# A change to a kernel

A Trainium2 kernel in Tile for eight cores. Each change is traced through the code before it is run; then its result is given, and at the end why.

## The inputs

From the reference program:

~~~python
D_MODEL = 1024
BATCH = 1
SEQ = 1024
DEPTH = 2
HEAD_DIM = 64
N_MIX_HEADS = D_MODEL // HEAD_DIM
HEADS_A = (3 * N_MIX_HEADS) // 8
HEADS_B = (3 * N_MIX_HEADS) // 8
HEADS_C = N_MIX_HEADS - HEADS_A - HEADS_B
Q_LORA = D_MODEL // 4
KV_LORA = D_MODEL // 8
QK_NOPE = HEAD_DIM
QK_ROPE = HEAD_DIM // 2
V_DIM_A = HEAD_DIM
DILATED_PAIRS = ((128, 1), (512, 4), (2048, 16))
GRID_W = 64
NA_ROWS = 8
NA_COLS = 16
NA_QCOLS = 16
NA_KCOLS = 2 * NA_COLS
D_FF = 4 * D_MODEL
ROPE_THETA = 10000.0
Q_BLOCK = 128
NORM_EPS = 1e-6
NEG_INF = -1e30
COLS_A = Q_LORA + KV_LORA + QK_ROPE
COLS_B = 3 * HEADS_B * HEAD_DIM
COLS_C = 3 * HEADS_C * HEAD_DIM
IN_COLS = COLS_A + COLS_B + COLS_C
WIDTH_A = HEADS_A * V_DIM_A
WIDTH_B = HEADS_B * HEAD_DIM
WIDTH_C = HEADS_C * HEAD_DIM
MIX_WIDTH = WIDTH_A + WIDTH_B + WIDTH_C
kernel_name = "hybrid_mla_dilated_natten_encoder"
_drawn_inputs = setup_float32
def setup_float32(seed: int = 0) -> dict:
    key = jax.random.key(0)
    ks = jax.random.split(key, 16)
    def normal(k, shape, scale):
        return jax.random.normal(k, shape, dtype=jnp.float32) * scale
    def gain(k, shape):
        return 1.0 + 0.02 * jax.random.normal(k, shape, dtype=jnp.float32)
    return {
        "x": normal(ks[0], (BATCH, SEQ, D_MODEL), 1.0),
        "g_mix": gain(ks[1], (DEPTH, D_MODEL)),
        "w_in": normal(ks[2], (DEPTH, D_MODEL, IN_COLS), D_MODEL ** -0.5),
        "q_norm": gain(ks[3], (DEPTH, Q_LORA)),
        "w_uq": normal(ks[4], (DEPTH, Q_LORA, HEADS_A * (QK_NOPE + QK_ROPE)), Q_LORA ** -0.5),
        "kv_norm": gain(ks[5], (DEPTH, KV_LORA)),
        "w_ukv": normal(ks[6], (DEPTH, KV_LORA, HEADS_A * (QK_NOPE + V_DIM_A)), KV_LORA ** -0.5),
        "rpb": normal(ks[7], (DEPTH, HEADS_C, 2 * NA_ROWS - 1, 2 * NA_COLS - 1), 0.1),
        "out_norm_a": gain(ks[8], (DEPTH, WIDTH_A)),
        "out_norm_b": gain(ks[9], (DEPTH, WIDTH_B)),
        "out_norm_c": gain(ks[10], (DEPTH, WIDTH_C)),
        "w_out": normal(ks[11], (DEPTH, MIX_WIDTH, D_MODEL), MIX_WIDTH ** -0.5),
        "g_mlp": gain(ks[12], (DEPTH, D_MODEL)),
        "w_mlp_in": normal(ks[13], (DEPTH, D_MODEL, D_FF), D_MODEL ** -0.5),
        "w_mlp_out": normal(ks[14], (DEPTH, D_FF, D_MODEL), D_FF ** -0.5),
        "g_final": gain(ks[15], (D_MODEL,)),
    }
def setup_float32(seed=0):
    import zlib
    import numpy as np
    out = dict(_drawn_inputs(seed))
    spreads = {}
    factors = {'q_norm': 6.867,
     'kv_norm': 3.184,
     'out_norm_a': 5.173,
     'out_norm_b': 5.138,
     'out_norm_c': 5.828,
     'g_mlp': 3.05,
     'g_final': 2.871}
    for name, (base, spread) in spreads.items():
        noise = np.random.default_rng([zlib.crc32(name.encode()), seed]).standard_normal(out[name].shape)
        drawn = base * np.exp(spread * noise) if base else spread * noise
        out[name] = jnp.asarray(drawn.astype(out[name].dtype))
    for name, factor in factors.items():
        out[name] = (out[name] * factor).astype(out[name].dtype)
    return out
def setup_inputs():
    return {k: jnp.asarray(v).astype(jnp.bfloat16) for k, v in setup_float32(0).items()}
~~~

## The kernel

This version passes the check below. Parts that the changes do not touch are left out, as marked.

~~~python
import numpy as np
import ml_dtypes
import concourse.bass as bass
from concourse import mybir
F32 = mybir.dt.float32
F16 = mybir.dt.float16
BF = mybir.dt.bfloat16
AF = mybir.ActivationFunctionType
OP = mybir.AluOpType
AX = mybir.AxisListType
NEG = -1e30
GROUPS = [list(range(8))]
ALL = ("core_a", "core_b", "hbm")
def input_shard_spec():
    return {
        "x": (None, ALL, None),
        "w_mlp_in": (None, None, ALL),
        "w_mlp_out": (None, ALL, None),
    }
def _tables():
    t = np.arange(1024)
    cnt = np.zeros((1024, 1024))
# ... lines 23 to 44 left out
def kernel(tc, ins, outs):
# ... lines 46 to 55 left out
    def first_block(p):
        return (p + 5) // 8 + (p + 4) // 8 + (p + 3) // 8
    win_t = first_block(nc.tensor.partition_id())
    win_g = first_block(nc.gpsimd.partition_id())
    slot_v = nc.s_assert_within(9 + 2 * first_block(pid_v) - 2 * pid_v, 1, 9)
    with tc.sbuf_pool(name="const", bufs=1) as cp, tc.sbuf_pool(name="wts", bufs=1) as wp, \
            tc.sbuf_pool(name="work", bufs=1) as sp, tc.sbuf_pool(name="work2", bufs=2) as sp2, \
            tc.psum_pool(name="pbig", bufs=3) as pb, tc.psum_pool(name="psm", bufs=1) as ps, tc.psum_pool(name="pacc", bufs=1) as pacc:
        def big(dt=F32, shape=(128, 1024), name="big"):
            return pb.tile(list(shape), dt, name=name, tag="big")
        def sm(dt=F32, shape=(128, 512), name="sm"):
            return ps.tile(list(shape), dt, name=name, tag="sm")
        def acc():
            return pacc.tile([128, 512], F32, name="acc", tag="acc")
        x_bf = sp2.tile([128, 1024], BF, name="x_bf", tag="hn")
        nc.sync.dma_start(out=x_bf[:], in_=ins["x"][0])
        ident_b = cp.tile([128, 128], BF, name="ident_b")
        nc.scalar.dma_start(out=ident_b[:], in_=id_d[:, :])
        gain_bf = cp.tile([54, 128], BF, name="gain_bf")
        row = 0
        gains = {}
        for nm, n, q in (("g_mix", 8, nc.sync), ("q_norm", 2, nc.sync), ("kv_norm", 1, nc.scalar), ("out_norm_a", 3, nc.scalar), ("out_norm_b", 3, nc.scalar), ("out_norm_c", 2, nc.scalar), ("g_mlp", 8, nc.scalar)):
            gains[nm] = (row, n)
            q.dma_start(out=gain_bf[row:row + 2 * n, :], in_=ins[nm].rearrange("l (c p) -> (l c) p", p=128))
            row += 2 * n
        rpb_sb = cp.tile([60, 2, 31], BF, name="rpb_sb")
        nc.gpsimd.dma_start(out=rpb_sb[:], in_=ins["rpb"].rearrange("l h r u -> (h r) l u"))
        zz = cp.tile([64, 127], BF, name="zz")
        nc.gpsimd.dma_start(out=zz[:], in_=zz_d[:, :])
        rope_t = cp.tile([128, 288], F32, name="rope_t")
        nc.sync.dma_start(out=rope_t[:], in_=rope_d[bass.ds(pid * 128, 128), :])
        maskc = cp.tile([128, 10, 64], BF, name="maskc")
        nc.sync.dma_start(out=maskc[:], in_=mc_d[bass.ds(pid * 128, 128), :].rearrange("p (r c) -> p r c", c=64))
        W = {}
        def load_wi(l, nms, gate=None):
            wi = ins["w_in"][l]
            src = {"A": (0, 416), "Bk": (800, 384), "Bv": (1184, 384), "Bq": (416, 384),
                   "Ck": (1824, 256), "Cv": (2080, 256), "Cq": (1568, 256)}
            for nm in nms:
                if nm == "uq":
                    t = wp.tile([128, 2, 576], BF, name="w_uq")
                    ap = ins["w_uq"][l].rearrange("(c p) n -> p c n", p=128)
                elif nm == "ukv":
                    t = wp.tile([128, 1, 768], BF, name="w_ukv")
                    ap = ins["w_ukv"][l].rearrange("(c p) n -> p c n", p=128)
                else:
                    c0, n = src[nm]
                    t = wp.tile([128, 8, n], BF, name="w_" + nm)
                    ap = wi[:, c0:c0 + n].rearrange("(c p) n -> p c n", p=128)
                W[nm] = t
                touch(t[0:1, 0, 0:1], gate)
                nc.sync.dma_start(out=t[:], in_=ap)
        def touch(dst, gate):
            if gate is not None:
                nc.gpsimd.tensor_copy(dst, gate)
        def load_rest(l, gate):
            W["o"] = wp.tile([128, 8, 1024], BF, name="w_o")
            W["m1"] = wp.tile([128, 8, 512], BF, name="w_m1")
            W["m2"] = wp.tile([128, 4, 1024], BF, name="w_m2")
            for h in range(2):
                touch(W["o"][0:1, 4 * h, 0:1], gate)
                nc.sync.dma_start(out=W["o"][:, 4 * h:4 * h + 4, :], in_=ins["w_out"][l, 512 * h:512 * h + 512].rearrange("(c p) n -> p c n", p=128))
            for h in range(2):
                touch(W["m1"][0:1, 4 * h, 0:1], gate)
                nc.sync.dma_start(out=W["m1"][:, 4 * h:4 * h + 4, :], in_=ins["w_mlp_in"][l, 512 * h:512 * h + 512].rearrange("(c p) n -> p c n", p=128))
            for h in range(2):
                touch(W["m2"][0:1, 2 * h, 0:1], gate)
                nc.sync.dma_start(out=W["m2"][:, 2 * h:2 * h + 2, :], in_=ins["w_mlp_out"][l, 256 * h:256 * h + 256].rearrange("(c p) n -> p c n", p=128))
        load_wi(0, ["Bk", "Bv", "A", "ukv", "Bq", "uq"])
        mb = cp.tile([128, 1024], BF, name="mb")
        gfin = cp.tile([128, 1024], BF, name="gfin")
        ident = cp.tile([128, 128], F16, name="ident")
        nc.vector.tensor_copy(ident[:], ident_b[:])
        mhalf = cp.tile([128, 1], F32, name="mhalf")
# ... lines 130 to 132 left out
        gain = cp.tile([128, 54], F32, name="gain")
        nc.vector.tensor_copy(gain[:], gain_ps[:])
        def gcol(nm, l):
            r0, n = gains[nm]
            return gain[:, r0 + l * n:r0 + (l + 1) * n]
        x_sb = sp.tile([128, 1024], F32, name="x_sb")
        nc.gpsimd.tensor_copy(x_sb[:], x_bf[:])
        locA = sp.tile([128, 1158], F16, name="locA")
        nc.gpsimd.memset(locA[:], 1.0)
        locB = sp.tile([128, 768], F16, name="locB")
        locC = sp.tile([128, 512], F16, name="locC")
        mc = cp.tile([128, 4, 10, 64], BF, name="mc")
        rpt = cp.tile([64, 4, 10], BF, name="rpt")
        rpf = cp.tile([64, 4, 20], BF, name="rpf")
        nc.vector.memset(rpf[:], 0.0)
        def rstd_of(ss):
            r = sp2.tile([128, 1], F32, name="rs_r", bufs=3)
            t = sp2.tile([128, 1], F32, name="rs_t", bufs=3)
            nc.vector.tensor_scalar(t[:], ss, 1e-6, None, op0=OP.add)
            nc.gpsimd.tensor_tensor(r[:], t[:], mhalf[:], op=OP.pow)
            return r
        junk = sp.tile([128, 1024], BF, name="junk")
        def meansq(ap, n, acc_out, part=None):
            w = n if part is None else part
            nc.scalar.activation(junk[:, 0:w], ap, AF.Square, scale=float(n ** -0.5), accum_out=acc_out)
        def warm(n, src):
            t = acc()
            for _ in range(n):
                nc.tensor.matmul(t[:], ident_b[:], src, start=True, stop=True)
        def normed_T(src, gname, l, dst, after=None, ss=None, fill=(0, 0), anchor=None):
            if ss is None:
                ss = sp2.tile([128, 1], F32, name="ss")
# ... lines 165 to 168 left out
            hn = sp2.tile([128, 1024], F16, name="hn", tag="hn")
# ... lines 170 to 196 left out
        def rope(dst, src, nh, half, tab, eng, r=None):
            cs = rope_t[:, tab:tab + half]
            sn = rope_t[:, tab + half:tab + 2 * half]
            sm_ = rope_t[:, tab + 2 * half:tab + 3 * half]
            t1 = sp2.tile([128, nh, 2, half], F16, name="rope1", tag="rope1_%d" % (nh * half), bufs=1)
            t2 = sp2.tile([128, nh, 2, half], F16, name="rope2", tag="rope2_%d" % (nh * half), bufs=1)
            def mul(o, i, a):
                a = a.unsqueeze(1).broadcast_to([128, nh, half])
                if r is None:
                    nc.vector.tensor_tensor(o, i, a, op=OP.mult)
                else:
                    nc.vector.scalar_tensor_tensor(o, i, r, a, op0=OP.mult, op1=OP.mult)
            mul(t1[:, :, 0, :], src[:, :, 0, :], cs)
            mul(t2[:, :, 0, :], src[:, :, 1, :], sm_)
            mul(t1[:, :, 1, :], src[:, :, 1, :], cs)
            mul(t2[:, :, 1, :], src[:, :, 0, :], sn)
            eng.tensor_tensor(dst, t1[:], t2[:], op=OP.add)
        TA_Q, TA_K, TB_Q, TB_K = 0, 48, 96, 192
# ... lines 215 to 217 left out
        for l in range(2):
            hT = sp.tile([128, 8, 128], F16, name="hT", tag="hT")
            if l == 0:
                normed_T(x_bf, "g_mix", 0, hT)
            else:
                normed_T(x_sb, "g_mix", l, hT, ss=ss_next, fill=(6, 3), anchor=yr[3][:, 6:8, :])
            def proj(dst, w):
                for c in range(8):
                    nc.tensor.matmul(dst, hT[:, c, :], w[:, c, :], start=(c == 0), stop=(c == 7))
            qTA = sp.tile([128, 6, 128], F16, name="qTA")
            qTB = sp.tile([128, 3, 128], F16, name="qTB")
            qTC = sp.tile([128, 2, 128], F16, name="qTC")
            gatA = sp.tile([128, 8, 1158], F16, name="gatA", tag="gA")
            gatB = sp.tile([128, 8, 768], F16, name="gatB", tag="gB")
            gatC = sp.tile([128, 8, 512], F16, name="gatC", tag="gC")
            gatC24 = gatC[:].rearrange("p b (s f) -> p (b s) f", s=2)
            locCv = locC[:].rearrange("p (s f) -> p s f", s=2)
            def hv(ap, nh, half):
                return ap.rearrange("p (h t f) -> p h t f", h=nh, t=2)
            with tc.collective(replica_groups=GROUPS, shared_outs=[gatA[:], gatB[:], gatC[:]], sems=3) as cc:
                def gather(i, gat, loc):
                    cc.remote_dma_broadcast_einops(gat, loc[:], remote_sem=cc.sems[i], repeat="R p f -> S p R f")
                    cc.wait_inc(cc.sems[i], 16, acquire=[gat])
                def transposes(dst, src, n, w=128):
                    for j in range(n):
                        nc.tensor.transpose(dst[0:w, j, :], src[:, w * j:w * j + w], ident[:])
                pk = big()
                proj(pk[:, 0:384], W["Bk"])
                krB = sp.tile([128, 384], F16, name="krB")
# ... lines 247 to 249 left out
                nc.scalar.copy(locB[:, 384:768], pv[:, 0:384])
                pa = big()
                proj(pa[:, 0:160], W["A"][:, :, 256:416])
                can = sp.tile([128, 384], F16, name="can")
                nc.scalar.copy(can[:, 256:384], pa[:, 0:128])
                ssa = sp2.tile([128, 2], F32, name="ssa")
                meansq(pa[:, 0:128], 128, ssa[:, 1:2])
                rk = rstd_of(ssa[:, 1:2])
                krow = sp.tile([128, 6, 96], F16, name="krow")
                kpe = sp2.tile([128, 32], F16, name="kpe")
                tk = sm(F16, (128, 3, 128))
                transposes(tk, krB, 3)
                nc.vector.tensor_copy(locB[:, 0:384], tk[:].rearrange("p h q -> p (h q)"))
                gather(1, gatB[:], locB)
                if l == 0:
                    touch(mb[0:1, 0:1], locB[0:1, 0:1])
                    nc.sync.dma_start(out=mb[:], in_=mb_d[bass.ds(pid * 128, 128), :])
                    load_wi(0, ["Ck", "Cv", "Cq"], locB[0:1, 0:1])
                rope(kpe[:].rearrange("p (a t f) -> p a t f", a=1, t=2), pa[:, 128:160].rearrange("p (a t f) -> p a t f", a=1, t=2), 1, 16, TA_K, nc.vector)
                nc.vector.tensor_copy(krow[:, :, 64:96], kpe[:].unsqueeze(1).broadcast_to([128, 6, 32]))
                caT = sp.tile([128, 3, 128], F16, name="caT")
                tpa = big(F16, (128, 1, 128))
                transposes(tpa, can[:, 256:384], 1)
                nc.scalar.activation(caT[:, 2, :], tpa[:, 0, :], AF.Copy, scale=gcol("kv_norm", l))
                pq = big()
                proj(pq[:, 0:384], W["Bq"])
                kv = big()
                for t in range(2):
                    nc.tensor.matmul(kv[:, 512 * t:512 * t + 384], caT[:, 2, :], W["ukv"][:, 0, 384 * t:384 * t + 384], start=True, stop=True)
                kvv = kv[:].rearrange("p (t f) -> p t f", t=2)[:, :, 0:384].rearrange("p t (h d) -> p t h d", d=128)
                nc.vector.tensor_scalar(krow[:].rearrange("p (t h) d -> p t h d", t=2)[:, :, :, 0:64], kvv[:, :, :, 0:64], rk[:], None, op0=OP.mult)
                nc.scalar.activation(locA[:, 768:1158].rearrange("p (t h d) -> p t h d", t=2, d=65)[:, :, :, 0:64], kvv[:, :, :, 64:128], AF.Copy, scale=rk[:])
                krq = sp.tile([128, 384], F16, name="qrB")
                rope(hv(krq[:], 6, 32), hv(pq[:, 0:384], 6, 32), 6, 32, TB_Q, nc.vector)
                paq = big()
                proj(paq[:, 0:256], W["A"][:, :, 0:256])
                nc.scalar.copy(can[:, 0:256], paq[:, 0:256])
                meansq(paq[:, 0:256], 256, ssa[:, 0:1])
                tpk = sm(F16, (128, 6, 128))
                transposes(tpk, krow[:].rearrange("p h d -> p (h d)"), 6, 96)
                nc.vector.tensor_copy(locA[0:96, 0:768], tpk[0:96, :, :].rearrange("p h q -> p (h q)"))
                gather(0, gatA[:], locA)
                rq = rstd_of(ssa[:, 0:1])
                tpa = big(F16, (128, 2, 128))
                transposes(tpa, can[:, 0:256], 2)
                for j in range(2):
                    nc.scalar.activation(caT[:, j, :], tpa[:, j, :], AF.Copy, scale=gcol("q_norm", l)[:, j:j + 1])
                tq = sm(F16, (128, 3, 128))
                transposes(tq, krq, 3)
                nc.vector.tensor_copy(qTB[:], tq[:])
                krC = sp.tile([128, 256], F16, name="krC")
                pC = {}
                def keys_C1():
                    pC["k"] = sm()
                    proj(pC["k"][:, 0:256], W["Ck"])
                    pC["v"] = acc()
                    proj(pC["v"][:, 0:256], W["Cv"])
                def keys_C2():
                    nc.scalar.copy(krC[:], pC["k"][:, 0:256])
                def keys_C3():
                    nc.scalar.copy(locCv[:, :, 128:256], pC["v"][:, 0:256].rearrange("p (s f) -> p s f", s=2))
                def keys_C4():
                    tk = sm(F16, (128, 2, 128))
                    transposes(tk, krC, 2)
                    nc.vector.tensor_copy(locCv[:, :, 0:128].rearrange("p s (i f) -> p s i f", i=2), tk[:].rearrange("p i (s f) -> p s i f", s=2))
                    gather(2, gatC[:], locC)
                qrow = sp.tile([128, 6, 96], F16, name="qrow")
                qrC = sp.tile([128, 256], F16, name="qrC")
                def queries_A1():
                    rqs = sp2.tile([128, 1], F32, name="rqs")
                    nc.vector.tensor_scalar(rqs[:], rq[:], float(96 ** -0.5), None, op0=OP.mult)
                    wv = W["uq"][:].rearrange("p c (h d) -> p c h d", d=96)
                    qn = acc()
                    for c in range(2):
                        nc.tensor.matmul(qn[:, 0:384], caT[:, c, :], wv[:, c, :, 0:64], start=(c == 0), stop=(c == 1))
                    qp = sm()
                    for c in range(2):
                        nc.tensor.matmul(qp[:, 0:192], caT[:, c, :], wv[:, c, :, 64:96], start=(c == 0), stop=(c == 1))
                    nc.scalar.activation(qrow[:, :, 0:64], qn[:, 0:384].rearrange("p (h d) -> p h d", d=64), AF.Copy, scale=rqs[:])
                    rope(qrow[:, :, 64:96].rearrange("p h (t f) -> p h t f", t=2), hv(qp[:, 0:192], 6, 16), 6, 16, TA_Q, nc.vector, rq[:])
                def queries_A2():
                    tpq = sm(F16, (128, 6, 128))
                    transposes(tpq, qrow[:].rearrange("p h d -> p (h d)"), 6, 96)
                    nc.vector.tensor_copy(qTA[0:96, :, :], tpq[0:96, :, :])
                def queries_C1():
                    pq = sm()
                    proj(pq[:, 0:256], W["Cq"])
                    nc.scalar.mul(qrC[:], pq[:, 0:256], 0.125)
                def queries_C2():
                    tq = sm(F16, (128, 2, 128))
                    transposes(tq, qrC, 2)
                    nc.vector.tensor_copy(qTC[:], tq[:])
                kw = {}
                st_C = {}
                o_all = sp.tile([128, 1024], F32, name="o_all")
                mixT = sp.tile([128, 8, 128], F16, name="mixT")
                oacc = {}
                rsum = {}
                def div(nm, c0, h0, n, den):
                    d = 65 if nm == "A" else 64
                    o = oacc[nm]
                    rc = sp2.tile([128, n], F32, name="rc", tag="rc", bufs=2)
                    nc.vector.reciprocal(rc[:], den)
                    nc.vector.tensor_tensor(o_all[:, c0:c0 + 64 * n].rearrange("p (h d) -> p h d", d=64), o[:, 0:d * n].rearrange("p (h d) -> p h d", d=d)[:, :, 0:64], rc[:].unsqueeze(2).broadcast_to([128, n, 64]), op=OP.mult)
                def norm_stages(nm, c0, n):
                    st = {}
                    def f1():
                        ss = sp2.tile([128, 1], F32, name="ss")
                        meansq(o_all[:, 128 * c0:128 * (c0 + n)], 128 * n, ss[:])
                        st["r"] = rstd_of(ss[:])
                    def f2():
                        st["on"] = sp2.tile([128, 128 * n], F16, name="on", tag="on")
                        nc.vector.tensor_scalar(st["on"][:], o_all[:, 128 * c0:128 * (c0 + n)], st["r"][:], None, op0=OP.mult)
                    def f3():
                        tp = sm(F16, (128, n, 128))
                        transposes(tp, st["on"], n)
                        nc.vector.tensor_tensor(mixT[:, c0:c0 + n, :], tp[:], gcol(nm, l).unsqueeze(2).broadcast_to([128, n, 128]), op=OP.mult)
                    return [f1, f2, f3]
                def unit_A(h):
                    st = {}
                    def f0():
                        S = big()
                        for t in range(2):
                            nc.tensor.matmul(S[:, 512 * t:512 * t + 512], qTA[0:96, h, :], gatA[0:96, 4 * t:4 * t + 4, 128 * h:128 * h + 128], start=True, stop=True)
                        st["mh"] = sp2.tile([128, 1], F16, name="mh", tag="mh", bufs=4)
                        nc.vector.tensor_reduce(st["mh"][:], S[:], AX.X, OP.max, negate=True)
                    def f1():
                        mt = sm()
                        nc.tensor.matmul(mt[96:97, 0:128], st["mh"][:], ident[:], start=True, stop=True, tile_position=(0, 96))
                        nc.scalar.copy(qTA[96:97, h, :], mt[96:97, 0:128])
                    def f1b():
                        T = big()
                        Tv = T[:].rearrange("p (b q) -> p b q", b=8)
                        for j in range(8):
                            nc.tensor.matmul(Tv[:, j, :], gatA[0:97, j, 128 * h:128 * h + 128], qTA[0:97, h, :], start=(j % 4 == 0), stop=(j % 4 == 3), skip_group_check=True)
                        st["P"] = sp2.tile([128, 8, 128], F16, name="P", tag="P", bufs=4)
                        nc.scalar.activation(st["P"][:].rearrange("p b q -> p (b q)"), T[:], AF.Exp)
                    def f2():
                        if h == 0:
                            oacc["A"] = acc()
                        o = oacc["A"]
                        for j in range(8):
                            nc.tensor.matmul(o[:, 65 * h:65 * h + 65], st["P"][:, j, :], gatA[:, j, 768 + 65 * h:768 + 65 * h + 65], start=(j == 0), stop=(j == 7), skip_group_check=True)
                        if h == 5:
                            div("A", 0, 0, 6, o[:, 0:390].rearrange("p (h d) -> p h d", d=65)[:, :, 64])
                    return [f0, f1, f1b, f2] + (norm_stages("out_norm_a", 0, 3) if h == 5 else [])
                def unit_BC(nm, i):
                    st = {}
                    B = nm == "B"
                    nk, nb, nh = (1024, 8, 6) if B else (640, 5, 4)
                    qT = qTB if B else qTC
                    def f0():
                        S = [big(), big()]
                        w = nk // 2
                        for t in range(2):
                            for a in range(2):
                                lo = 64 * a
                                rhs = gatB[lo:lo + 64, 4 * t:4 * t + 4, 128 * i:128 * i + 128] if B else kw[0][lo:lo + 64, 5 * t:5 * t + 5, 64 * i:64 * i + 64]
                                nc.tensor.matmul(S[a][:, 512 * t:512 * t + w], qT[lo:lo + 64, i, :], rhs, start=True, stop=True)
                        st["s"] = []
                        for a in range(2):
                            sx = sp2.tile([128, 2, w], F32, name="sx", tag="sx", bufs=4)
                            m = sp2.tile([128, 1], F32, name="m", tag="m", bufs=6)
                            msk = (mb[:] if B else mc[:, 2 * i + a].rearrange("p r c -> p (r c)")).rearrange("p (t f) -> p t f", t=2)
                            nc.vector.tensor_tensor_reduce(out=sx[:], in0=S[a][:].rearrange("p (t f) -> p t f", t=2)[:, :, 0:w], in1=msk, scale=-1.0, scalar=3e38, op0=OP.add, op1=OP.min, accum_out=m[:])
                            st["s"].append((sx, m))
                    def f1e(between=lambda: None):
                        if i == 0:
                            rsum[nm] = sp2.tile([128, 6], F32, name="rsum", tag="rsum", bufs=2)
                        st["P"] = []
                        for a, (sx, m) in enumerate(st["s"]):
                            P = sp2.tile([128, nk], F16, name="P", tag="P", bufs=4)
                            nc.scalar.activation(P[:], sx[:].rearrange("p t f -> p (t f)"), AF.Exp, bias=m[:], scale=-1.0, accum_out=rsum[nm][:, 2 * i + a:2 * i + a + 1])
                            st["P"].append(P)
                            if a == 0:
                                between()
                    def f1t():
                        st["PT"] = []
                        for a in range(2):
                            tp = (big if a else sm)(F16, (128, 8, 128))
                            for j in range(nb):
                                nc.tensor.transpose(tp[:, j, :], st["P"][a][:, 128 * j:128 * j + 128], ident[:])
                            PT = sp2.tile([128, 8, 128], F16, name="PT", tag="PT", bufs=4)
                            (nc.scalar.copy if a and B else nc.vector.tensor_copy)(PT[:, 0:nb], tp[:, 0:nb])
                            st["PT"].append(PT)
                    def f2():
                        if i == 0:
                            oacc[nm] = acc()
                        o = oacc[nm]
                        for a, PT in enumerate(st["PT"]):
                            h = 2 * i + a
                            for j in range(nb):
                                rhs = gatB[:, j, 384 + 64 * h:384 + 64 * h + 64] if B else gatC24[:, bass.ds(2 * win_t + 2 * j + h // 2, 1), 128 + 64 * (h % 2):192 + 64 * (h % 2)]
                                nc.tensor.matmul(o[:, 64 * h:64 * h + 64], PT[:, j, :], rhs, start=(j == 0), stop=(j == nb - 1), skip_group_check=True)
                        if h == nh - 1 and B:
                            div(nm, 384, 0, nh, rsum[nm][:, 0:nh])
                    return [f0, f1e, f1t, f2]
                Bu = [unit_BC("B", i) for i in range(3)]
                Au = [unit_A(h) for h in range(6)]
                Cu = [unit_BC("C", i) for i in range(2)]
                nB = norm_stages("out_norm_b", 3, 3)
                nA = norm_stages("out_norm_a", 0, 3)
                with tc.manual_schedule(engines={mybir.EngineType.PE, mybir.EngineType.Activation, mybir.EngineType.DVE}):
                    Bu[0][0]()
                    keys_C1()
                    Bu[0][1](keys_C2)
                    keys_C3()
                    Bu[1][0]()
                    Bu[0][2]()
                    keys_C4()
                    Bu[1][1]()
                    queries_A1()
                    Bu[2][0]()
                    Bu[0][3]()
                    Bu[1][2]()
                    queries_A2()
                    Bu[2][1]()
                    Au[0][0]()
                    Bu[1][3]()
                    Bu[2][2]()
                    Au[1][0]()
                    Au[0][1]()
                    queries_C1()
                    Bu[2][3]()
                    Au[2][0]()
                    Au[1][1]()
                    Au[0][2]()
                    queries_C2()
                    nB[0]()
                    Au[3][0]()
                    Au[2][1]()
                    Au[1][2]()
                    nB[1]()
                    Au[0][3]()
                    Au[4][0]()
                    Au[3][1]()
                    Au[2][2]()
                    nB[2]()
                    Au[1][3]()
                    load_rest(l, mixT[0:1, 3, 0:1])
                    kw[0] = sp.tile([128, 10, 128], F16, name="kwin", tag="hT")
                    nc.gpsimd.tensor_copy(kw[0][:], gatC24[:, bass.ds(2 * win_g, 10), 0:128])
                    Au[5][0]()
                    Au[4][1]()
                    Au[3][2]()
                    Au[2][3]()
                    Cu[0][0]()
                    Au[5][1]()
                    Au[4][2]()
                    Au[3][3]()
                    Cu[1][0]()
                    Au[5][2]()
                    Cu[0][1]()
                    Au[4][3]()
                    Cu[1][1]()
                    Au[5][3]()
                    Cu[0][2]()
                    nA[0]()
                    Cu[1][2]()
                    Cu[0][3]()
                    nA[1]()
                    nA[2]()
                    Cu[1][3]()
                    oc = oacc["C"]
                    rc = sp2.tile([128, 4], F32, name="rc", tag="rc", bufs=2)
                    nc.vector.reciprocal(rc[:], rsum["C"][:, 0:4])
                    on = sp2.tile([128, 256], F16, name="on", tag="on")
                    nc.vector.tensor_tensor(on[:].rearrange("p (h d) -> p h d", d=64), oc[:, 0:256].rearrange("p (h d) -> p h d", d=64), rc[:].unsqueeze(2).broadcast_to([128, 4, 64]), op=OP.mult)
                    ss = sp2.tile([128, 1], F32, name="ss")
                    meansq(on[:], 256, ss[:])
                    po = big()
                    def out_ab(t):
                        for k, c in enumerate((3, 4, 5, 0, 1, 2)):
                            nc.tensor.matmul(po[:, 512 * t:512 * t + 512], mixT[:, c, :], W["o"][:, c, 512 * t:512 * t + 512], start=(k == 0), stop=(k == 5))
                    out_ab(0)
                    tp = sm(F16, (128, 2, 128))
                    transposes(tp, on, 2)
                    nc.vector.tensor_tensor(mixT[:, 6:8, :], tp[:], gcol("out_norm_c", l).unsqueeze(2).broadcast_to([128, 2, 128]), op=OP.mult)
                    rC = rstd_of(ss[:])
                    out_ab(1)
                    nc.vector.tensor_tensor(x_sb[:], x_sb[:], po[:], op=OP.add)
                    ss2 = sp2.tile([128, 2], F32, name="ss2")
                    pc = big()
                    for t in range(2):
                        for c in (6, 7):
                            nc.tensor.matmul(pc[:, 512 * t:512 * t + 512], mixT[:, c, :], W["o"][:, c, 512 * t:512 * t + 512], start=(c == 6), stop=(c == 7))
                        nc.vector.scalar_tensor_tensor(x_sb[:, 512 * t:512 * t + 512], pc[:, 512 * t:512 * t + 512], rC[:], x_sb[:, 512 * t:512 * t + 512], op0=OP.mult, op1=OP.add)
                        meansq(x_sb[:, 512 * t:512 * t + 512], 1024, ss2[:, t:t + 1], 512)
            if l == 0:
                touch(gfin[0:1, 0:1], locC[0:1, 0:1])
                nc.sync.dma_start(out=gfin[:], in_=ins["g_final"].rearrange("(o n) -> o n", o=1).broadcast_to([128, 1024]))
            ss_out = sp2.tile([128, 1], F32, name="ss")
            nc.vector.tensor_tensor(ss_out[:], ss2[:, 0:1], ss2[:, 1:2], op=OP.add)
            h2T = sp.tile([128, 8, 128], F16, name="h2T")
            hga = sp.tile([128, 4, 8, 2, 128], F16, name="hga", tag="gA")
            hg = [hga[:, t] for t in range(4)]
            yrt = [sp.tile([128, 2, 8, 256], BF, name="yr%d" % t, tag="g" + "BC"[t]) for t in range(2)]
            yr = [yrt[t // 2][:, t % 2] for t in range(4)]
            with tc.collective(replica_groups=GROUPS, shared_outs=[hga[:], yrt[0][:], yrt[1][:]], sems=8) as cc:
                def send(t):
                    cc.remote_dma_broadcast_einops(hg[t].rearrange("p r c q -> p r (c q)"), h2T[:, 2 * t:2 * t + 2, :].rearrange("p c q -> p (c q)"), remote_sem=cc.sems[t], repeat="R p f -> S p R f")
                normed_T(x_sb, "g_mlp", l, h2T, lambda t: (send(2 * t), send(2 * t + 1)), ss=ss_out, fill=(7, 0 if l == 0 else 6), anchor=mixT[:, 4:8, :])
                for t in range(4):
                    cc.wait_inc(cc.sems[t], 16, acquire=[hg[t]])
                if l == 0:
                    bias_tables(1)
                zT = sp.tile([128, 4, 1024], BF, name="zT", tag="zT")
                pz = {}
                def mm1(f, ts):
                    for t in ts:
                        for j in range(2):
                            for u in range(2):
                                nc.tensor.matmul(pz[f][:, 512 * u:512 * u + 512], W["m1"][:, 2 * t + j, 128 * f:128 * f + 128], hg[t][:, 4 * u:4 * u + 4, j, :], start=(t == 0 and j == 0), stop=(t == 3 and j == 1))
                def relu2(f):
                    for u in range(2):
                        rl = sp2.tile([128, 512], F16, name="rl", tag="P", bufs=4)
                        nc.scalar.activation(rl[:], pz[f][:, 512 * u:512 * u + 512], AF.Relu)
                        nc.vector.tensor_tensor(zT[:, f, 512 * u:512 * u + 512], rl[:], rl[:], op=OP.mult)
                for f in range(3):
                    pz[f] = big()
                for t in range(3):
                    for f in range(3):
                        mm1(f, [t])
                for f in range(3):
                    mm1(f, [3])
                    relu2(f)
                    if f == 0 and l == 0:
                        load_wi(1, ["Bk", "Bv", "A", "ukv", "Bq", "uq", "Ck", "Cv", "Cq"], zT[0:1, 0, 0:1])
                pz[3] = big()
                mm1(3, range(4))
                relu2(3)
                for t in range(4):
                    y = sp2.tile([128, 8, 256], BF, name="y", tag="sx", bufs=4)
                    for R in range(0, 8, 4):
                        py = big(F32, (128, 4, 256))
                        for k in range(4):
                            for f in range(4):
                                nc.tensor.matmul(py[:, k, :], zT[:, f, 128 * (R + k):128 * (R + k) + 128], W["m2"][:, f, 256 * t:256 * t + 256], start=(f == 0), stop=(f == 3))
                        for k in range(0, 4, 2):
                            (nc.scalar.copy if k else nc.vector.tensor_copy)(y[:, R + k:R + k + 2, :], py[:, k:k + 2, :])
                    cc.remote_dma_broadcast_einops(yr[t], y[:], remote_sem=cc.sems[4 + t], rearrange="R p S f -> S p R f")
                    cc.wait_inc(cc.sems[4 + t], 16, acquire=[yr[t]])
            ss4 = sp2.tile([128, 4], F32, name="ss4")
# ... lines 593 to 599 left out
            ss_next = sp2.tile([128, 1], F32, name="ss")
            nc.vector.tensor_reduce(ss_next[:], ss4[:], AX.X, OP.add)
        r = rstd_of(ss_next[:])
        ob = sp.tile([128, 1024], BF, name="ob", tag="zT")
        nc.vector.scalar_tensor_tensor(ob[:], x_sb[:], r[:], gfin[:], op0=OP.mult, op1=OP.mult)
        og = [sp.tile([128, 8, 512], BF, name="og%d" % t, tag="g" + "BC"[t]) for t in range(2)]
# ... lines 606 to 613 left out
~~~

## The check

Each version is built for the chip and then run in the instruction-level simulator with its race detector on. The run must end, and the outputs must be finite and agree with the reference within bounds. A version can fail by a data race, a semaphore race, a deadlock, NaN or inf, wrong values, a read of memory that it has not written, or a refusal by the build. The simulator fills memory that was never written with NaN and refuses most reads of bytes that still belong to an earlier tile. Tile gives a tile its slot at its first write; tiles of one tag take their slots in the order in which the code first writes them, while other ready work may be reordered; a deadlock over slots is found when the kernel is built. The race detector takes semaphore waits and drains, with what follows from them, as order. Queue order serves between TensorE's matmuls and transposes, except in the row-tile case below; on another engine it does not order a compute instruction's write after an earlier compute instruction's read, whatever the distance. It also counts as data races, when nothing orders them, two engines on one PSUM bank and 32-partition quadrant, reads included; two matmuls from different row tiles of one tiling mode into one bank and quadrant; and two Pool instructions in which different Q7 cores both read or both write the same 16 partitions, the cores being counted from each operand's start partition. A wait on an engine's compute instruction covers its earlier compute instructions. Most reads of SBUF or PSUM bytes last written under another tensor's name are refused, padding included.

## Change 1, to the kernel above

~~~diff
--- before.py
+++ after.py
@@ -90,7 +90,7 @@
         def load_wi(l, nms, gate=None):
             wi = ins["w_in"][l]
             src = {"A": (0, 416), "Bk": (800, 384), "Bv": (1184, 384), "Bq": (416, 384),
-                   "Ck": (1824, 256), "Cv": (2080, 256), "Cq": (1568, 256)}
+                   "Cqk": (1568, 512), "Cv": (2080, 256)}
             for nm in nms:
                 if nm == "uq":
                     t = wp.tile([128, 2, 576], BF, name="w_uq")
@@ -264,7 +264,7 @@
                 if l == 0:
                     touch(mb[0:1, 0:1], locB[0:1, 0:1])
                     nc.sync.dma_start(out=mb[:], in_=mb_d[bass.ds(pid * 128, 128), :])
-                    load_wi(0, ["Ck", "Cv", "Cq"], locB[0:1, 0:1])
+                    load_wi(0, ["Cqk", "Cv"], locB[0:1, 0:1])
                 rope(kpe[:].rearrange("p (a t f) -> p a t f", a=1, t=2), pa[:, 128:160].rearrange("p (a t f) -> p a t f", a=1, t=2), 1, 16, TA_K, nc.vector)
                 nc.vector.tensor_copy(krow[:, :, 64:96], kpe[:].unsqueeze(1).broadcast_to([128, 6, 32]))
                 caT = sp.tile([128, 3, 128], F16, name="caT")
@@ -297,24 +297,26 @@
                 tq = sm(F16, (128, 3, 128))
                 transposes(tq, krq, 3)
                 nc.vector.tensor_copy(qTB[:], tq[:])
-                krC = sp.tile([128, 256], F16, name="krC")
+                krC = sp.tile([128, 512], F16, name="krC")
                 pC = {}
                 def keys_C1():
                     pC["k"] = sm()
-                    proj(pC["k"][:, 0:256], W["Ck"])
-                    pC["v"] = acc()
-                    proj(pC["v"][:, 0:256], W["Cv"])
+                    proj(pC["k"][:], W["Cqk"])
                 def keys_C2():
-                    nc.scalar.copy(krC[:], pC["k"][:, 0:256])
+                    nc.scalar.copy(krC[:], pC["k"][:])
                 def keys_C3():
-                    nc.scalar.copy(locCv[:, :, 128:256], pC["v"][:, 0:256].rearrange("p (s f) -> p s f", s=2))
+                    pv = acc()
+                    proj(pv[:, 0:256], W["Cv"])
+                    nc.scalar.copy(locCv[:, :, 128:256], pv[:, 0:256].rearrange("p (s f) -> p s f", s=2))
                 def keys_C4():
-                    tk = sm(F16, (128, 2, 128))
-                    transposes(tk, krC, 2)
-                    nc.vector.tensor_copy(locCv[:, :, 0:128].rearrange("p s (i f) -> p s i f", i=2), tk[:].rearrange("p i (s f) -> p s i f", s=2))
+                    tk = sm(F16, (128, 4, 128))
+                    transposes(tk, krC, 4)
+                    nc.vector.tensor_copy(locCv[:, :, 0:128].rearrange("p s (i f) -> p s i f", i=2), tk[:, 2:4].rearrange("p i (s f) -> p s i f", s=2))
+                    nc.vector.tensor_scalar(qTC[:], tk[:, 0:2], 0.125, None, op0=OP.mult)
                     gather(2, gatC[:], locC)
+                    kw[0] = sp.tile([128, 10, 128], F16, name="kwin", tag="hT")
+                    nc.gpsimd.tensor_copy(kw[0][:], gatC24[:, bass.ds(2 * win_g, 10), 0:128])
                 qrow = sp.tile([128, 6, 96], F16, name="qrow")
-                qrC = sp.tile([128, 256], F16, name="qrC")
                 def queries_A1():
                     rqs = sp2.tile([128, 1], F32, name="rqs")
                     nc.vector.tensor_scalar(rqs[:], rq[:], float(96 ** -0.5), None, op0=OP.mult)
@@ -331,14 +333,6 @@
                     tpq = sm(F16, (128, 6, 128))
                     transposes(tpq, qrow[:].rearrange("p h d -> p (h d)"), 6, 96)
                     nc.vector.tensor_copy(qTA[0:96, :, :], tpq[0:96, :, :])
-                def queries_C1():
-                    pq = sm()
-                    proj(pq[:, 0:256], W["Cq"])
-                    nc.scalar.mul(qrC[:], pq[:, 0:256], 0.125)
-                def queries_C2():
-                    tq = sm(F16, (128, 2, 128))
-                    transposes(tq, qrC, 2)
-                    nc.vector.tensor_copy(qTC[:], tq[:])
                 kw = {}
                 st_C = {}
                 o_all = sp.tile([128, 1024], F32, name="o_all")
@@ -390,15 +384,13 @@
                         o = oacc["A"]
                         for j in range(8):
                             nc.tensor.matmul(o[:, 65 * h:65 * h + 65], st["P"][:, j, :], gatA[:, j, 768 + 65 * h:768 + 65 * h + 65], start=(j == 0), stop=(j == 7), skip_group_check=True)
-                        if h == 5:
-                            div("A", 0, 0, 6, o[:, 0:390].rearrange("p (h d) -> p h d", d=65)[:, :, 64])
-                    return [f0, f1, f1b, f2] + (norm_stages("out_norm_a", 0, 3) if h == 5 else [])
+                    return [f0, f1, f1b, f2] + ([])
                 def unit_BC(nm, i):
                     st = {}
                     B = nm == "B"
                     nk, nb, nh = (1024, 8, 6) if B else (640, 5, 4)
                     qT = qTB if B else qTC
-                    def f0():
+                    def f0(mid=lambda: None):
                         S = [big(), big()]
                         w = nk // 2
                         for t in range(2):
@@ -413,6 +405,8 @@
                             msk = (mb[:] if B else mc[:, 2 * i + a].rearrange("p r c -> p (r c)")).rearrange("p (t f) -> p t f", t=2)
                             nc.vector.tensor_tensor_reduce(out=sx[:], in0=S[a][:].rearrange("p (t f) -> p t f", t=2)[:, :, 0:w], in1=msk, scale=-1.0, scalar=3e38, op0=OP.add, op1=OP.min, accum_out=m[:])
                             st["s"].append((sx, m))
+                            if a == 0:
+                                mid()
                     def f1e(between=lambda: None):
                         if i == 0:
                             rsum[nm] = sp2.tile([128, 6], F32, name="rsum", tag="rsum", bufs=2)
@@ -441,22 +435,20 @@
                             for j in range(nb):
                                 rhs = gatB[:, j, 384 + 64 * h:384 + 64 * h + 64] if B else gatC24[:, bass.ds(2 * win_t + 2 * j + h // 2, 1), 128 + 64 * (h % 2):192 + 64 * (h % 2)]
                                 nc.tensor.matmul(o[:, 64 * h:64 * h + 64], PT[:, j, :], rhs, start=(j == 0), stop=(j == nb - 1), skip_group_check=True)
-                        if h == nh - 1 and B:
-                            div(nm, 384, 0, nh, rsum[nm][:, 0:nh])
+                        if h == nh - 1:
+                            div(nm, 384 if B else 768, 0, nh, rsum[nm][:, 0:nh])
                     return [f0, f1e, f1t, f2]
                 Bu = [unit_BC("B", i) for i in range(3)]
                 Au = [unit_A(h) for h in range(6)]
                 Cu = [unit_BC("C", i) for i in range(2)]
                 nB = norm_stages("out_norm_b", 3, 3)
-                nA = norm_stages("out_norm_a", 0, 3)
+                nC = norm_stages("out_norm_c", 6, 2)
                 with tc.manual_schedule(engines={mybir.EngineType.PE, mybir.EngineType.Activation, mybir.EngineType.DVE}):
                     Bu[0][0]()
                     keys_C1()
                     Bu[0][1](keys_C2)
-                    keys_C3()
-                    Bu[1][0]()
+                    Bu[1][0](lambda: (keys_C3(), keys_C4()))
                     Bu[0][2]()
-                    keys_C4()
                     Bu[1][1]()
                     queries_A1()
                     Bu[2][0]()
@@ -464,75 +456,68 @@
                     Bu[1][2]()
                     queries_A2()
                     Bu[2][1]()
-                    Au[0][0]()
+                    Cu[0][0]()
                     Bu[1][3]()
                     Bu[2][2]()
+                    Cu[0][1]()
+                    Cu[1][0]()
+                    Bu[2][3]()
+                    load_rest(l, o_all[0:1, 384:385])
+                    Cu[0][2]()
+                    Cu[1][1]()
+                    nB[0]()
+                    Au[0][0]()
+                    Cu[0][3]()
+                    Cu[1][2]()
+                    nB[1]()
                     Au[1][0]()
                     Au[0][1]()
-                    queries_C1()
-                    Bu[2][3]()
+                    Cu[1][3]()
+                    nB[2]()
+                    nC[0]()
                     Au[2][0]()
                     Au[1][1]()
                     Au[0][2]()
-                    queries_C2()
-                    nB[0]()
+                    nC[1]()
                     Au[3][0]()
                     Au[2][1]()
                     Au[1][2]()
-                    nB[1]()
+                    nC[2]()
                     Au[0][3]()
-                    Au[4][0]()
-                    Au[3][1]()
-                    Au[2][2]()
-                    nB[2]()
-                    Au[1][3]()
-                    load_rest(l, mixT[0:1, 3, 0:1])
-                    kw[0] = sp.tile([128, 10, 128], F16, name="kwin", tag="hT")
-                    nc.gpsimd.tensor_copy(kw[0][:], gatC24[:, bass.ds(2 * win_g, 10), 0:128])
-                    Au[5][0]()
-                    Au[4][1]()
-                    Au[3][2]()
-                    Au[2][3]()
-                    Cu[0][0]()
+                    for h in (4, 5):
+                        Au[h][0]()
+                        Au[h - 1][1]()
+                        Au[h - 2][2]()
+                        Au[h - 3][3]()
                     Au[5][1]()
                     Au[4][2]()
                     Au[3][3]()
-                    Cu[1][0]()
                     Au[5][2]()
-                    Cu[0][1]()
                     Au[4][3]()
-                    Cu[1][1]()
+                    po = big()
+                    def out_bc(t):
+                        for k, c in enumerate((3, 4, 5, 6, 7)):
+                            nc.tensor.matmul(po[:, 512 * t:512 * t + 512], mixT[:, c, :], W["o"][:, c, 512 * t:512 * t + 512], start=(k == 0), stop=(k == 4))
+                    out_bc(0)
                     Au[5][3]()
-                    Cu[0][2]()
-                    nA[0]()
-                    Cu[1][2]()
-                    Cu[0][3]()
-                    nA[1]()
-                    nA[2]()
-                    Cu[1][3]()
-                    oc = oacc["C"]
-                    rc = sp2.tile([128, 4], F32, name="rc", tag="rc", bufs=2)
-                    nc.vector.reciprocal(rc[:], rsum["C"][:, 0:4])
-                    on = sp2.tile([128, 256], F16, name="on", tag="on")
-                    nc.vector.tensor_tensor(on[:].rearrange("p (h d) -> p h d", d=64), oc[:, 0:256].rearrange("p (h d) -> p h d", d=64), rc[:].unsqueeze(2).broadcast_to([128, 4, 64]), op=OP.mult)
+                    oc = oacc["A"][:, 0:390].rearrange("p (h d) -> p h d", d=65)
+                    rc = sp2.tile([128, 6], F32, name="rc", tag="rc", bufs=2)
+                    nc.vector.reciprocal(rc[:], oc[:, :, 64])
+                    on = sp2.tile([128, 384], F16, name="on", tag="on")
+                    nc.vector.tensor_tensor(on[:].rearrange("p (h d) -> p h d", d=64), oc[:, :, 0:64], rc[:].unsqueeze(2).broadcast_to([128, 6, 64]), op=OP.mult)
                     ss = sp2.tile([128, 1], F32, name="ss")
-                    meansq(on[:], 256, ss[:])
-                    po = big()
-                    def out_ab(t):
-                        for k, c in enumerate((3, 4, 5, 0, 1, 2)):
-                            nc.tensor.matmul(po[:, 512 * t:512 * t + 512], mixT[:, c, :], W["o"][:, c, 512 * t:512 * t + 512], start=(k == 0), stop=(k == 5))
-                    out_ab(0)
-                    tp = sm(F16, (128, 2, 128))
-                    transposes(tp, on, 2)
-                    nc.vector.tensor_tensor(mixT[:, 6:8, :], tp[:], gcol("out_norm_c", l).unsqueeze(2).broadcast_to([128, 2, 128]), op=OP.mult)
+                    meansq(on[:], 384, ss[:])
+                    out_bc(1)
+                    tp = sm(F16, (128, 3, 128))
+                    transposes(tp, on, 3)
+                    nc.vector.tensor_tensor(mixT[:, 0:3, :], tp[:], gcol("out_norm_a", l).unsqueeze(2).broadcast_to([128, 3, 128]), op=OP.mult)
                     rC = rstd_of(ss[:])
-                    out_ab(1)
                     nc.vector.tensor_tensor(x_sb[:], x_sb[:], po[:], op=OP.add)
                     ss2 = sp2.tile([128, 2], F32, name="ss2")
                     pc = big()
                     for t in range(2):
-                        for c in (6, 7):
-                            nc.tensor.matmul(pc[:, 512 * t:512 * t + 512], mixT[:, c, :], W["o"][:, c, 512 * t:512 * t + 512], start=(c == 6), stop=(c == 7))
+                        for c in range(3):
+                            nc.tensor.matmul(pc[:, 512 * t:512 * t + 512], mixT[:, c, :], W["o"][:, c, 512 * t:512 * t + 512], start=(c == 0), stop=(c == 2))
                         nc.vector.scalar_tensor_tensor(x_sb[:, 512 * t:512 * t + 512], pc[:, 512 * t:512 * t + 512], rC[:], x_sb[:, 512 * t:512 * t + 512], op0=OP.mult, op1=OP.add)
                         meansq(x_sb[:, 512 * t:512 * t + 512], 1024, ss2[:, t:t + 1], 512)
             if l == 0:
@@ -574,7 +559,7 @@
                     mm1(f, [3])
                     relu2(f)
                     if f == 0 and l == 0:
-                        load_wi(1, ["Bk", "Bv", "A", "ukv", "Bq", "uq", "Ck", "Cv", "Cq"], zT[0:1, 0, 0:1])
+                        load_wi(1, ["Bk", "Bv", "A", "ukv", "Bq", "uq", "Cqk", "Cv"], zT[0:1, 0, 0:1])
                 pz[3] = big()
                 mm1(3, range(4))
                 relu2(3)
~~~

### Trace

1. Hunks in order.
- `load_wi`: `Ck` and `Cq` merge into `Cqk`, columns 1568 to 2079; `Cv` is unchanged.
- The layer 0 and layer 1 call lists follow.
- `krC` grows to 512 columns. `pC["k"]` fills a whole `sm` bank. The `Cv` projection moves into `keys_C3` (`acc`). `keys_C4` makes four transposes, writes `locCv` and `qTC`, gathers on `cc.sems[2]`, then writes `kwin` (tag `hT`).
- `queries_C1`, `queries_C2` and `qrC` go.
- `unit_A` loses its `div`. `unit_BC` gains `mid`, and its `div` also serves C at `o_all` column 768.
- The schedule puts C before A; `load_rest` is gated on `o_all[0:1, 384:385]`; C is normalised through `nC`.
- The output projection takes chunks 3 to 7 in `po` and chunks 0 to 2 in `pc`, scaled by A's `rC`.

2. Weight columns. Does `Cqk` hold q and k where the transposes expect them? 1568 + 512 = 2080: columns 0:256 are the old `Cq` (1568), and 256:512 the old `Ck` (1824). `transposes(tk, krC, 4)` puts q in `tk[:, 0:2]` and k in `tk[:, 2:4]`. The copy to `locCv` takes 2:4 and the scaled write to `qTC` takes 0:2. Scaling by 0.125 after the F16 rounding is a power of two, so values barely move. No use of `W["Ck"]` or `W["Cq"]` is left in the printed lines.

3. Space and banks. `w_Cqk` is 8·512·2 = 8192 B, equal to the two former 4096 B tiles. `krC` is 1024 B against 512 + 512. SBUF does not grow. `proj(pC["k"][:], ...)` writes 512 F32, exactly the 2 KiB that the Trainium skill, under PSUM, allows one matmul output. `tk` is 4·128·2 = 1024 B in the same `sm` slot.

4. `sm` (one slot) at the start. Order: `pC["k"]`, then `tk` of `keys_C4`, then the transposes of `Bu[0][2]`. `keys_C2` reads `pC["k"]` inside `Bu[0][1]`, before `keys_C4`. Can the manual queues block each other? ACT runs exp of `Bu[0]` half 0, the `krC` copy, exp half 1, then the `locCv` values copy. DVE runs both reduces of `Bu[0][0]`, the first of `Bu[1][0]`, the two reads of `tk`, then the second reduce. PE runs `Bu[0][0]`, the `Cqk` projection, the `Bu[1][0]` scores, the `Cv` projection, then the transposes. DVE's `tk` read needs the transposes; these need the `krC` copy; that needs the first exp, which needs a reduce already ahead on DVE. No edge returns to the second reduce of `Bu[1][0]`, so the chain ends.

5. `big` (three slots) there. `Bu[0][0]` takes two; `Bu[1][0]` takes two more, the second after a reduce of `Bu[0][0]`. During `mid`, `S[1]` stays held, but `keys_C3` and `keys_C4` ask for `acc` and `sm` only.

6. `kwin` in the `hT` slot. It is first written by `nc.gpsimd.tensor_copy(kw[0][:], ...)` in `keys_C4`. Is `hT` still needed? Its last projections are `Cqk` in `keys_C1` and `Cv` in `keys_C3`; the `Cq` projection that came later is removed. So `hT` has no reader after `kwin` in code order. `kw = {}` is assigned before any call, and `kw[0]` is set before `Cu[0][0]`. The next layer's `hT` waits for `Cu[1][0]`, the last reader of `kwin`.

7. `kwin` data. `gather(2, ...)` with `cc.wait_inc(cc.sems[2], 16, acquire=[gat])` stands just above the copy, so its read of `gatC24` follows that acquire. Could Pool stall a sender? Every core issues its send before its own `kwin` copy, and `locC` is filled by ACT and DVE from work not behind `kwin`. The pows queued later serve norms, not this gather. No cross-core cycle shows.

8. `acc` (one slot). Writers in order: `pv` of `keys_C3`, `qn`, B from `Bu[0][3]`, C from `Cu[0][3]`, A from `Au[0][3]`. Readers: `pv` is copied at once; `qn` feeds `qrow` in `queries_A1`; B ends at `div` in `Bu[2][3]`, before `Cu[0][3]`; C ends at `div` in `Cu[1][3]`, before `Au[0][3]`; A ends at the `on` multiply. The tenures do not overlap.

9. Other rings, run by hand.
- `sx` (4): each unit's pair is consumed by its exp stage before the next unit's f0, from `Bu[1]` onward; `Cu[0][1]` precedes `Cu[1][0]`.
- `P` (4): `Cu[0]`'s pair is read in `Cu[0][2]`, ahead of `Cu[1][1]`; `Cu[1][2]` precedes `Au[0][2]`. Afterwards `Au[0][2]`, `Au[1][2]`, `Au[0][3]`, then one in and one out, so at most three are live.
- `PT` (4): `Cu[0][3]` precedes `Cu[1][2]`.
- `rsum` (2): C opens at `Cu[0][1]` while B lives until `Bu[2][3]`; two slots hold both.
- `on` (2): `nB[2]` precedes `nC[1]`, and `nC[2]` precedes A's.
- `rs_r` (3): `rq`'s last use in `queries_A1` precedes the norms.

10. Does each A unit run f0 to f3 in order? The h = 4 pass runs `Au[4][0]`, `Au[3][1]`, `Au[2][2]`, `Au[1][3]`; h = 5 runs `Au[5][0]`, `Au[4][1]`, `Au[3][2]`, `Au[2][3]`. The tail gives `Au[5][1]`, `Au[4][2]`, `Au[3][3]`, `Au[5][2]`, `Au[4][3]`, `Au[5][3]`. Every stage appears once, and `mh` (4) is never exceeded.

11. Gate of `load_rest`. `o_all[0:1, 384:385]` is written by B's `div`, at column 384, in `Bu[2][3]` on the line before. It is read under the same tile, F32 into BF on Pool, within SBUF. The `W["o"]` load is emitted ahead of `out_bc(0)`.

12. Normalisation. `div("C", 768, ...)` fills `o_all[:, 768:1024]` from `rsum["C"][:, 0:4]`; `nC` squares those 256 columns, scales, and writes `mixT[:, 6:8]` with `out_norm_c`. `nB` gives `mixT[:, 3:6]`. A divides by `oc[:, :, 64]`, the ones column from `locA`'s memset, as the former `div` did; `meansq(on[:], 384, ...)` gives its mean square and `rC` scales `pc` per row. RMS scaling commutes with the product by `W["o"]`, so the arithmetic is that of the passing form with A and C exchanged.

13. Accumulation. `out_bc` opens at chunk 3 and closes at chunk 7; `pc` opens at 0 and closes at 2. Each half is its own bank, so no `start` clears an open group. `Au[5][3]`, between the halves of `po`, writes the separate `acc` bank. `po` and `pc` take two of three `big` slots; earlier `T` tiles end at their exps.

14. Row tiles. C's scores use rows 0 and 64 into `S[0]` and `S[1]`, different slots. Each slot's former tenant was read by DVE or ACT before reuse, and such a wait orders the earlier matmuls. No two row tiles meet in a bank unordered.

15. Later readers. `anchor=mixT[:, 4:8, :]` is written by then through `nB[2]` and `nC[2]`. `mc` is read earlier than before, yet `bias_tables` and its calls are partly left out; the printed call `bias_tables(1)` still lies between the layers, after `Cu[1][0]` of layer 0.

16. Weighing. No fault was met. The riskiest new access is the early `kwin` write into `hT`'s slot. It closes on `proj(pv[:, 0:256], W["Cv"])`, now the last use of `hT` and ahead of `keys_C4`, and on the `wait_inc` acquire for its source. The forecast is that the version passes.

Verdict before the run: it passes the check (chance of passing: 90 in 100).

### Result

The version passed the check.

## Why change 1 passed

A near version read memory that it had not written, or went out of bounds:

~~~text
concourse.bass_interp.WorkerFailure: Worker process crashed during simulation: 1 (exit code 1), 2 (exit code 1), 3 (exit code 1), 4 (exit code 1), 5 (exit code 1), 6 (exit code 1), 7 (exit code 1), 8 (exit code 1)
Worker 1 raised RuntimeError: Attempt to read data for sbuf tensor locC_225 (id: 27) accessed memory that's partially uninitialized
(The other workers' errors are in this exception's `raised`, and on stderr.)
~~~

From that version to this one:

~~~diff
--- before.py
+++ after.py
@@ -448,6 +448,5 @@
                     keys_C1()
                     Bu[0][1](keys_C2)
-                    Bu[1][0](keys_C4)
-                    keys_C3()
+                    Bu[1][0](lambda: (keys_C3(), keys_C4()))
                     Bu[0][2]()
                     Bu[1][1]()
~~~

The place most easily broken is the send of `locC`. `gather(2, gatC[:], locC)` pushes `loc[:]` whole, and `locC` has no memset in the printed lines. Its 512 columns come from two writers. `keys_C3` copies the value halves, `locCv[:, :, 128:256]` (256 columns). `keys_C4` copies the key halves, `locCv[:, :, 0:128]` (256 columns), and then issues the gather.

The line that keeps this right is `Bu[1][0](lambda: (keys_C3(), keys_C4()))`. Both writes are traced before the send, so the send depends on both.

The near version passed `keys_C4` alone as `mid` and called `keys_C3()` afterwards. Its send was therefore traced with half of each row unwritten. The message names `locC_225` as "partially uninitialized", which fits the 256 missing value columns. The instruction is not named, but in the printed lines only `gather(2, gatC[:], locC)` reads the value columns: the other reader, `touch(gfin[0:1, 0:1], locC[0:1, 0:1])`, takes a key column that is written by then. It is layer 0's gather, since in layer 1 the tile would already hold layer 0's values.

The rule comes from the code and the checker: a read traced before a write cannot wait for that write, and the simulator refuses most reads of bytes never written, the send of `locC` included. Tile orders accesses as they are traced, so it adds semaphores but does not move the later write ahead of the send.

The `kwin` copy is safe because it reads `gatC24` after the gather's `acquire=[gat]`, and `hT`'s last projection stands in `keys_C3`.

On a chip. No chip run of this version is shown, and a pass in the simulator leaves that open.

The trace in hindsight. The forecast was right. Steps 4 and 7 come nearest to the real risk. Step 4 lists the "`locCv` values copy" but uses it only against deadlock. Step 7 says "`locC` is filled by ACT and DVE" without checking that both fills are traced before `gather(2, ...)`, which is the point that the near version failed on.

One count in step 9 is loose: "at most three are live" for the A units' `P` tiles recounts to two, as `Au[0][3]` follows `Au[1][2]` and each later allocation is followed by a read. The bound still holds within four slots.

Step 15 rested partly on the left-out `bias_tables`. The pass settles, for the simulator, that `mc` is ready for the earlier C scores and that the early `kwin` write builds without a slot deadlock.

To carry over. When a reordering moves a send that reads a whole tile, list every writer of that tile's parts and check that each is traced before the send, above all where no memset covers the rest.
